# A change to a kernel

A Trainium2 kernel in raw Bass. Each change is traced through the code before it is run; then its result is given, and at the end why.

## The inputs

From the reference program:

~~~python
D_MODEL = 1024
BATCH = 1
SEQ = 512
DEPTH = 1
HEAD_DIM = 64
MIX_WIDTH = D_MODEL
DIFF_VDIM = 2 * HEAD_DIM
DIFF_HEADS = (MIX_WIDTH // 2) // DIFF_VDIM
SB_HEADS = (MIX_WIDTH // 2) // HEAD_DIM
DIFF_QK = DIFF_HEADS * 2 * HEAD_DIM
DIFF_V = DIFF_HEADS * DIFF_VDIM
SB_W = SB_HEADS * HEAD_DIM
IN_COLS = 2 * DIFF_QK + DIFF_V + 3 * SB_W
Q_BLOCK = 128
N_GROUPS = 4
EXPERTS_PER_GROUP = 8
TOP_K_IN_GROUP = 2
D_EXPERT = 256
N_MOD = 6
EPS = 1e-6
kernel_name = "hymba_diff_stickbreak_hmoe_block"
_drawn_inputs = setup_inputs
def setup_inputs(seed: int = 0) -> dict:
    key = jax.random.key(seed)
    ks = jax.random.split(key, 24)
    f32 = jnp.float32
    L, D, d = DEPTH, D_MODEL, HEAD_DIM
    G, E, F = N_GROUPS, EXPERTS_PER_GROUP, D_EXPERT
    nrm = lambda k, shape, s: jax.random.normal(k, shape, f32) * s
    return {
        "x": nrm(ks[0], (BATCH, SEQ, D), 1.0),
        "c": nrm(ks[1], (BATCH, D), 1.0),
        "w_ada": nrm(ks[2], (L, D, N_MOD * D), 0.5 * D ** -0.5),
        "b_ada": nrm(ks[3], (L, N_MOD * D), 0.02),
        "g_attn": 1.0 + nrm(ks[4], (L, D), 0.05),
        "w_in": nrm(ks[5], (L, D, IN_COLS), D ** -0.5),
        "q_norm_g": 1.0 + nrm(ks[6], (L, d), 0.05),
        "k_norm_g": 1.0 + nrm(ks[7], (L, d), 0.05),
        "lambda_q1": nrm(ks[8], (L, d), 0.1),
        "lambda_k1": nrm(ks[9], (L, d), 0.1),
        "lambda_q2": nrm(ks[10], (L, d), 0.1),
        "lambda_k2": nrm(ks[11], (L, d), 0.1),
        "diff_out_g": 1.0 + nrm(ks[12], (L, DIFF_VDIM), 0.05),
        "sb_out_g": 1.0 + nrm(ks[13], (L, d), 0.05),
        "w_out": nrm(ks[14], (L, MIX_WIDTH, D), MIX_WIDTH ** -0.5),
        "g_ffn": 1.0 + nrm(ks[15], (L, D), 0.05),
        "w_group": nrm(ks[16], (L, D, G), D ** -0.5),
        "b_group": nrm(ks[17], (L, G), 0.01),
        "w_erouter": nrm(ks[18], (L, G, D, E), D ** -0.5),
        "b_expert": nrm(ks[19], (L, G, E), 0.01),
        "w1": nrm(ks[20], (L, G, E, D, F), D ** -0.5),
        "w3": nrm(ks[21], (L, G, E, D, F), D ** -0.5),
        "w2": nrm(ks[22], (L, G, E, F, D), F ** -0.5),
    }
def setup_inputs(seed=0):
    import zlib
    import numpy as np
    out = dict(_drawn_inputs(seed))
    spreads = {}
    factors = {'g_attn': 3.439,
     'q_norm_g': 6.832,
     'k_norm_g': 7.317,
     'lambda_q1': 4.368,
     'lambda_k1': 8.0,
     'lambda_q2': 8.0,
     'diff_out_g': 5.338,
     'sb_out_g': 4.548,
     'g_ffn': 3.164,
     'b_group': 8.0,
     'b_expert': 8.0}
    for name, (base, spread) in spreads.items():
        noise = np.random.default_rng([zlib.crc32(name.encode()), seed]).standard_normal(out[name].shape)
        drawn = base * np.exp(spread * noise) if base else spread * noise
        out[name] = __import__('jax').numpy.asarray(drawn.astype(out[name].dtype))
    for name, factor in factors.items():
        out[name] = (out[name] * factor).astype(out[name].dtype)
    return out
~~~

## The kernel

This version passes the check below. Parts that the changes do not touch are left out, as marked.

~~~python
from contextlib import ExitStack
import concourse.bass as bass
from concourse import mybir
F32 = mybir.dt.float32
F32R = mybir.dt.float32r
BF16 = mybir.dt.bfloat16
I32 = mybir.dt.int32
ALU = mybir.AluOpType
ACT = mybir.ActivationFunctionType
X = mybir.AxisListType.X
P = 128
T = 512
D = 1024
NT = T // P
KD = D // P
HD = 64
# ... lines 17 to 25 left out
MAXOV = 2 * T // (C + 1)
# ... lines 27 to 34 left out
ZCOLS = 1280
XT_BANK = (2, 3, 4, 5, 6, 7, 1, 2)
def plan_jobs():
    head = [("qk", n) for n in range(8)] + [("v", t, 0) for t in range(NT)] + [("gate", 0, 0), ("gate", 0, 1)]
    steps = {s: [] for s in range(20)}
    halves = [(job, part) for job in [("sq", n) for n in range(4)] + [("sk", n) for n in range(4)]
              + [("v", n, 1) for n in range(NT)] for part in range(2)]
    for s in range(16):
        for _ in range(2 if s < 8 else 1):
            steps[s].append(halves.pop(0))
    steps[3].append((("col", 2), None))
    steps[7].append((("col", 3), None))
    steps[9] += [(("gate", 1, 0), None), (("shift_router",), None)]
    steps[11].append((("gate", 1, 1), None))
    ended = {s: [job for job, part in steps[s] if part != 0] for s in range(20)}
    order = head + [job for s in range(20) for job in ended[s]]
    return head, steps, ended, {j: n for n, j in enumerate(order)}
SHIFT_A, SCALE_A, GATE_A, SHIFT_F, SCALE_F, GATE_F = range(6)
DIFF_STEPS, STICK_0 = NT * DH + 2, NT * DH
STEPS = STICK_0 + SH + 4
def fin_step(f):
    return 4 * f + 5 if f < DH else STICK_0 + 2 * (f - DH) + 3
def plan_transposes():
    order = []
    for s in range(STEPS):
        if 1 <= s <= NT * DH:
            order.append(("unit", s - 1))
        order += [("fin", f) for f in range(2 * DH) if s == fin_step(f) + 2]
    return order, {w: n for n, w in enumerate(order)}
def plan_releases(job_no):
    freed, count = {}, [0, 0]
    for job, n in sorted(job_no.items(), key=lambda kv: kv[1]):
        if job[0] == "qk":
            freed[job] = ("qk", job[1] + 1)
# ... lines 69 to 72 left out
def hymba_block(nc, x, c, w_ada, b_ada, g_attn, w_in, q_norm_g, k_norm_g, lambda_q1, lambda_k1,
                lambda_q2, lambda_k2, diff_out_g, sb_out_g, w_out, g_ffn, w_group, b_group,
                w_erouter, b_expert, w1, w3, w2, out):
    head_jobs, step_parts, step_jobs, job_no = plan_jobs()
    job_at = {n: job for job, n in job_no.items()}
    T_order, T_no = plan_transposes()
    freed = plan_releases(job_no)
    xn_dram = nc.dram_tensor("xn_rows", (T, D), F32, kind="Internal").ap()
    y_dram = nc.dram_tensor("pair_rows", (2 * T, D), F32, kind="Internal").ap()
    with ExitStack() as ctx:
        def sb(name, shape, dt=F32):
            return ctx.enter_context(nc.sbuf_tensor(name, shape, dt))
        placed = {}
        def placed_sb(name, shape):
            placed[name] = (nc.sbuf_base + 31) // 32 * 32
            return sb(name, shape)
        def rounded(name, shape, over, column=0):
# ... lines 90 to 105 stand in the diff
        small = sb("small", [P, 296])
        router_row = sb("router_row", [1, 2, NR])
        tri_bf = sb("tri_bf", [P, P], BF16)
        ones_bf = sb("ones_bf", [P, P], BF16)
# ... lines 110 to 121 stand in the diff
        prob = work[:, 0:2048].rearrange("p (r m k) -> p r m k", r=2, m=2)
        probT = work[:, 2048:3072].rearrange("p (r k) -> p r k", r=2)
        sqb = work[:, 3072:4096].rearrange("p (r k) -> p r k", r=2)
        rqk = work[:, 0:1024].rearrange("p (r k) -> p r k", r=2)
        soft = work[:, 3072:3072 + 2 * ZCOLS].rearrange("p (r k) -> p r k", r=2)
        stick = work[:, 5632:5632 + 2 * ZCOLS].rearrange("p (r k) -> p r k", r=2)
        xnb = work[:, 0:2048].rearrange("p (r k) -> p r k", r=2)
        x2T = work[:, 2048:4096].rearrange("p (r k) -> p r k", r=2)
        onehot = work[:, 2048:3072].rearrange("p (c s) -> p c s", c=2 * NT)
# ... lines 131 to 136 left out
        hT_f = hT[:].rearrange("p a b -> p (a b)")
        qk_f = qkT[:].rearrange("p a b -> p (a b)")
        val_f = val[:].rearrange("p a b -> p (a b)")
        mix_f = mixT[:].rearrange("p a b -> p (a b)")
        slots = [
# ... lines 142 to 146 left out
            (alibi[:].rearrange("p a b -> p (a b)"), obuf[:].rearrange("p a b -> p (a b)"), stage[:, 2, 2048:4096]),
# ... lines 148 to 173 left out
        wpair = cols(8).rearrange("p (k t) -> p k t", k=2)
        rev = cols(8)
        e64 = cols(32)
        zero32 = cols(32)
        pair_id = cols(8)
        b_iota = cols(2 * NQOV)
        assert at[0] <= 296
        banks = ctx.enter_context(nc.psum_tensor("banks", [P, 8, 512], F32))
# ... lines 182 to 188 stand in the diff
        quarter_in = [sem("quarter_in0"), sem("quarter_in1")]
        scale_used = sem("scale_used")
        consts_ready, memset_ready = sem("consts_ready"), sem("memset_ready")
        silu_c, shift_used, ada_used = sem("silu_c"), sem("shift_used"), sem("ada_used")
        col_a, mod_a = sem("col_a"), sem("mod_a")
        xn_ready, xT_done = sem("xn_ready"), sem("xT_done")
        hT_raw, hT_hi_ready, hT_lo_dve, hT_lo_pool = (sem(n) for n in ("hT_raw", "hT_hi_ready", "hT_lo_dve", "hT_lo_pool"))
        w_hi_ready, w_split = sem("w_hi_ready"), sem("w_split")
        job_done = sem("job_done")
        bank_free = [sem("bank_free0"), sem("bank_free1")]
        qk_raw, sq_ready, norm_done, rqk_ready = sem("qk_raw"), sem("sq_ready"), sem("norm_done"), sem("rqk_ready")
        qk_dve = sem("qk_dve")
        alibi_ready, lam_ready = sem("alibi_ready"), sem("lam_ready")
        score_done, max_ready, exp_ready, prob_ready = (sem(n) for n in (
            "score_done", "max_ready", "exp_ready", "prob_ready"))
        T_done, probT_ready, pv_done = sem("T_done"), sem("probT_ready"), sem("pv_done")
        o_copied, o_sums, o_rstd, o_ready, mix_ready = (sem(n) for n in (
            "o_copied", "o_sums", "o_rstd", "o_ready", "mix_ready"))
        z_done, ln_ready, soft_raw, soft_ready, tri_done, stick_raw, stick_ready, spv_done = (sem(n) for n in (
            "z_done", "ln_ready", "soft_raw", "soft_ready", "tri_done", "stick_raw", "stick_ready", "spv_done"))
        y_done, y_scaled, x2_ready = sem("y_done"), sem("y_scaled"), sem("x2_ready")
        xnb_ready, xn_stored, fT_done, x2T_ready, logits_done = (sem(n) for n in (
            "xnb_ready", "xn_stored", "fT_done", "x2T_ready", "logits_done"))
        wrA_ready = sem("wrA_ready")
        g_exp_in, g_exp, d_in, d_exp = sem("g_exp_in"), sem("g_exp"), sem("d_in"), sem("d_exp")
        masks_ready, rank_done, onehot_ready, table_done, table_ready = (sem(n) for n in (
            "masks_ready", "rank_done", "onehot_ready", "table_done", "table_ready"))
        plan_ready = sem("plan_ready")
        w1_in, w3_in, w2_in = ([sem(f"w{k}_in{n}") for n in range(R)] for k in (1, 3, 2))
        rows_in = [sem("rows_in0"), sem("rows_in1")]
        rows_zero = sem("rows_zero")
        h1_done = sem("h1_done")
        eT_done, he_mul, heT_ready, h_done, silu_ready, ge_ready, geT_done, geT_ready, ye_done, ysb_ready = (
            sem(n) for n in ("eT_done", "he_mul", "heT_ready", "h_done", "silu_ready", "ge_ready", "geT_done",
                             "geT_ready", "ye_done", "ysb_ready"))
        y_stored = [sem("y_stored0"), sem("y_stored1")]
        pairs_in = [sem(f"pairs_in{n}") for n in range(NT)]
        fin_a, fin_b, fin_c, out_stored = sem("fin_a"), sem("fin_b"), sem("fin_c"), sem("out_stored")
        eps_ready, consts_dve, lam_exp = sem("eps_ready"), sem("consts_dve"), sem("lam_exp")
        act_chain, dve_chain, pool_chain = sem("act_chain"), sem("dve_chain"), sem("pool_chain")
        x_rows = x.rearrange("b (t p) d -> (b p) t d", p=P)
# ... lines 230 to 238 left out
        def piece(n):
            w = stage[:, n % 2, :].rearrange("p (k n) -> p k n", k=KD if n < 6 else 4)
            return w, piece_in[n % 2], 16 * (n // 2 + 1)
# ... lines 242 to 260 left out
        for g in range(G):
            params.append((wr_raw[:, KD * (G + g * EG):KD * (G + (g + 1) * EG)],
                           w_erouter[:, g].rearrange("l (p k) e -> (l p) (k e)", k=KD)))
        for n, v in enumerate((lambda_q1, lambda_k1, lambda_q2, lambda_k2)):
            params.append((lam_in[:, n, :], row(v)))
        for m in range(2):
            part = slice(m * HD, (m + 1) * HD)
            params.append((gqk[part, 0:1], q_norm_g.rearrange("l (p o) -> (l p) o", o=1)))
            params.append((gqk[part, 1:2], k_norm_g.rearrange("l (p o) -> (l p) o", o=1)))
            params.append((out_g[part, 1:2], sb_out_g.rearrange("l (p o) -> (l p) o", o=1)))
        N_PARAMS = len(params)
        def split_chunk(n):
            raw, arrived, value = piece(n // 4)
# ... lines 274 to 279 stand in the diff
        def _(sp):
            def ada_quarter(dst, v, i):
                sp.dma_start(dst[i // 2][:, 2 * (i % 2):2 * (i % 2) + 2, :],
                             ada_v[:, 2 * i:2 * i + 2, v * D:(v + 1) * D]).then_inc(first_in[4 * v + i], 16)
            for t in range(NT):
                sp.dma_start(xr[:, t, :], x_rows[:, t, :]).then_inc(x_in[t], 16)
            for i in range(4):
                ada_quarter(shift_w, SHIFT_A, i)
            for i in range(4):
                ada_quarter(scale_w, SCALE_A, i)
            for n in range(8):
# ... lines 291 to 294 left out
                if n >= 2:
                    sp.wait_ge(job_done, job_no[IN_LAST[n - 2]] + 1)
                dst, arrived, _ = piece(n)
                src = in_v[:, :, n * 512:(n + 1) * 512] if n < 6 else out_v[:, 4 * (n - 6):4 * (n - 6) + 4, :]
                sp.dma_start(dst, src).then_inc(arrived, 16)
# ... lines 300 to 303 left out
            def load_pair(e0, e1, place, up_free, down_free):
                sp.wait_ge(h1_done, up_free)
                sp.dma_start(slots[2 * place][0], w1_v[e0]).then_inc(w1_in[place], 16)
                sp.dma_start(slots[2 * place + 1][0], w1_v[e1]).then_inc(w1_in[place], 16)
                sp.wait_ge(h_done, up_free)
                sp.dma_start(slots[2 * place][1], w3_v[e0]).then_inc(w3_in[place], 16)
                sp.dma_start(slots[2 * place + 1][1], w3_v[e1]).then_inc(w3_in[place], 16)
                sp.wait_ge(ye_done, down_free)
# ... lines 312 to 317 stand in the diff
            load_expert(1, 1)
            load_expert(2, 2)
            sp.wait_ge(max_ready, NT * DH)
            sp.dma_start(slots[5][0], w1_v[5]).then_inc(w1_in[2], 16)
            sp.dma_start(w2_dst[5], w2_v[5]).then_inc(w2_in[2], 16)
            sp.wait_ge(y_done, 2 * NT)
            load_expert(3, 3)
            load_expert(4, 4)
# ... lines 326 to 345 left out
            for t in range(NT):
                sp.wait_ge(fin_c, t + 1)
                sp.dma_start(out_rows[:, t, :], xr[:, t, :]).then_inc(out_stored, 16)
# ... lines 349 to 351 left out
        def _(pool):
# ... lines 353 to 368 left out
            link(g.iota(ramp, pattern=[[-1, T]], base=3 * P, channel_multiplier=1))
            for h in range(DH):
                slope = 2.0 ** (-8.0 * (h + 1) / DH)
                link(g.tensor_scalar(alibi[:, h, :], ramp, -slope, None, ALU.mult))
                g.affine_select(out=alibi[:, h, :], in_=alibi[:, h, :], pattern=[[-1, T]], compare_op=ALU.is_ge,
                                fill=-1e30, base=3 * P, channel_multiplier=1).then_inc(alibi_ready, 1)
            link(g.iota(ramp[:, 0:P], pattern=[[1, P]], base=0, channel_multiplier=0))
            g.tensor_copy(slot_iota, ramp[:, 0:P]).then_inc(memset_ready, 1)
            link(g.iota(ints[:, 0:32], pattern=[[C, E]], base=0, channel_multiplier=0))
            g.tensor_copy(e64, ints[:, 0:32]).then_inc(memset_ready, 1)
            link(g.iota(ints[:, 32:32 + 2 * NQOV], pattern=[[1, 2 * NQOV]], base=0, channel_multiplier=0))
            g.tensor_copy(b_iota, ints[:, 32:32 + 2 * NQOV]).then_inc(memset_ready, 1)
            link(g.iota(ints[:, 72:80], pattern=[[-1, 8]], base=8, channel_multiplier=0))
            g.tensor_copy(rev, ints[:, 72:80]).then_inc(memset_ready, 1)
            link(g.iota(ints[:, 48:56], pattern=[[T, 2], [P, NT]], base=1, channel_multiplier=1))
# ... lines 384 to 389 stand in the diff
                    if n == 0:
                        pool.wait_ge(scale_used, KD // 2)
# ... lines 392 to 398 stand in the diff
                        g.tensor_copy(wr[:, :, G:NR].rearrange("p k (g e) -> p g k e", g=G),
                                      wr_raw[:, KD * G:].rearrange("p (g k e) -> p g k e", g=G, k=KD)).then_inc(wr_ready, 1)
                    if n >= 2:
                        pool.wait_ge(ada_used, n - 1)
                    g.dma_start(dst, ada_v[:, 2 * i:2 * i + 2, v * D:(v + 1) * D]).then_inc(arrived, 16)
            def mask_tiles(v, r, ready):
                v0 = v[:, r, :]
                a = v0[:, 0:1024].rearrange("p (b k) -> p b k", b=2)[:, :, 0:P]
                g.affine_select(out=a, in_=a, pattern=[[0, 2], [1, P]], compare_op=ALU.is_gt, fill=0.0,
                                base=0, channel_multiplier=-1)
                a = v0[:, 896:1152].rearrange("p (b k) -> p b k", b=2)
                g.affine_select(out=a, in_=a, pattern=[[0, 2], [1, P]], compare_op=ALU.is_gt, fill=0.0,
                                base=0, channel_multiplier=-1).then_inc(ready, 1)
            for n in range(SH + 1):
                if n < SH:
                    pool.wait_ge(soft_raw, n + 1)
                    mask_tiles(soft, n % 2, soft_ready)
# ... lines 416 to 421 stand in the diff
                g.tensor_tensor(xh, xh, obuf[:, w % 2, :], ALU.add).then_inc(x2_ready, 1)
            g.memset(rows, 0.0).then_inc(rows_zero, 1)
            pool.wait_ge(table_ready, 1)
            pool.wait_ge(xn_stored, 16 * NT)
            pool.wait_ge(rows_zero, 1)
            def gather(q, r):
                g.indirect_dma_start(rows[:, r, :], None, xn_dram,
                                     bass.IndirectOffsetOnAxis(ap=tables[:, 0, q:q + 1], axis=0),
                                     bounds_check=T - 1, oob_is_err=False).then_inc(rows_in[r], 16)
            def scatter(q, r):
                g.indirect_dma_start(y_dram, bass.IndirectOffsetOnAxis(ap=tables[:, 1, q:q + 1], axis=0),
                                     ysb[:, r, :], None,
                                     bounds_check=2 * T - 1, oob_is_err=False).then_inc(y_stored[r], 16)
# ... lines 435 to 453 left out
        def _(act):
# ... lines 455 to 467 left out
            for t in range(NT):
                act.wait_ge(x_in[t], 16)
                link(a.activation(hT_f[:, 0:D], xr[:, t, :], ACT.Square, accum_out=ssx[:, t:t + 1]))
                link(a.activation(rx[:, t:t + 1], ssx[:, t:t + 1], ACT.Ln, bias=eps, scale=1.0 / D))
                link(a.activation(rx[:, t:t + 1], rx[:, t:t + 1], ACT.Exp, scale=-0.5))
                a.activation(xn[:, t, :], xr[:, t, :], ACT.Copy, scale=rx[:, t:t + 1]).then_inc(xn_ready, 1)
            act.wait_ge(mod_a, 1)
            for k in range(KD):
                act.wait_ge(xT_done, k + 1)
                a.activation(hT[:, k, :], banks[:, XT_BANK[k], :], ACT.Identity,
                             bias=mod[:, 0, k:k + 1], scale=mod[:, 1, k:k + 1]).then_inc(hT_raw, 1)
            def w_round(n):
# ... lines 480 to 486 stand in the diff
            act.wait_ge(lam_ready, 1)
            a.activation(lam[:, 2:4], lam[:, 0:2], ACT.Exp).then_inc(lam_exp, 1)
            def qk_evac(n):
                act.wait_ge(job_done, n + 1)
                if n >= 2:
                    act.wait_ge(norm_done, n - 1)
                src = banks[:, job_no[("qk", n)] % 2, :]
                a.activation(sqb[:, n % 2, :], src, ACT.Square).then_inc(sq_ready, 1)
                a.activation(qkT[:, n, :], src, ACT.Copy).then_inc(qk_raw, 1)
# ... lines 496 to 501 left out
            def job_evac(job):
                n = job_no[job]
                src = banks[:, n % 2, :]
                if job[0] == "v":
                    act.wait_ge(job_done, n + 1)
                    a.activation(val[:, job[1], job[2] * 512:job[2] * 512 + 512], src, ACT.Copy).then_inc(bank_free[n % 2], 1)
                elif job[0] == "sq":
                    act.wait_ge(job_done, n + 1)
                    a.activation(qkT[:, 8 + job[1], :], src, ACT.Copy, scale=HD ** -0.5).then_inc(bank_free[n % 2], 1)
                elif job[0] == "sk":
                    act.wait_ge(job_done, n + 1)
                    a.activation(qkT[:, 12 + job[1], :], src, ACT.Copy).then_inc(bank_free[n % 2], 1)
            for n in range(8):
                if n >= 1:
                    w_round(n + 2)
                if n == 7:
                    w_round(10)
                    w_round(11)
# ... lines 520 to 543 left out
            def mix_evac(f):
                act.wait_ge(T_done, T_no[("fin", f)] + 1)
                if f == DH:
                    act.wait_ge(job_done, job_no[("gate", 1, 1)] + 1)
                a.activation(mixT[:, f, :], banks[:, 6, :], ACT.Copy,
# ... lines 549 to 554 left out
                link(a.activation(v, zps[n % 2][:, 0:ZCOLS], ACT.Abs))
                link(a.activation(v, v, ACT.Exp, scale=-1.0))
                a.activation(v, v, ACT.Ln, bias=1.0).then_inc(ln_ready, 1)
            def stick_exp(n):
                act.wait_ge(tri_done, n + 1)
                if n >= 2:
                    act.wait_ge(spv_done, n - 1)
                a.activation(stick[:, n % 2, :], zps[n % 2][:, 0:ZCOLS], ACT.Exp).then_inc(stick_raw, 1)
            for s in range(STEPS):
# ... lines 564 to 569 stand in the diff
                    exp_unit(s)
                n = s - STICK_0
                if 0 <= n < SH:
                    softplus_parts(n)
                for f in range(DH):
                    if s == fin_step(f):
                        out_rstd(f)
                    if s == fin_step(f) + 2:
                        mix_evac(f)
# ... lines 579 to 585 left out
            for t in range(NT):
                act.wait_ge(x2_ready, 2 * t + 2)
                link(a.activation(obuf[:, 2:4, :].rearrange("p a b -> p (a b)"), xr[:, t, :], ACT.Square,
                                  accum_out=ss2[:, t:t + 1]))
                link(a.activation(r2[:, t:t + 1], ss2[:, t:t + 1], ACT.Ln, bias=eps, scale=1.0 / D))
# ... lines 591 to 593 left out
                a.activation(xnb[:, t % 2, :].rearrange("p (k j) -> p k j", k=KD),
                             xr[:, t, :].rearrange("p (j k) -> p k j", k=KD), ACT.Copy,
# ... lines 596 to 620 left out
        def _(dve):
# ... lines 622 to 648 left out
            def ada_quarter(vec, i):
                if i == 0 and vec in (2, 3):
                    dve.wait_ge(col_a, 1)
                if i == 0 and vec == 4:
                    dve.wait_ge(job_done, job_no[("gate", 0, 1)] + 1)
                if i == 0 and vec == 5:
                    dve.wait_ge(job_done, job_no[("col", 2)] + 1)
                n, src, arrived, value = quarter(vec, i)
                dve.wait_ge(arrived, value)
# ... lines 658 to 665 left out
                                   op0=ALU.add, op1=ALU.mult).then_inc(mod_a, 1)
            dve.wait_ge(mod_a, 1)
            def w_rest(n):
                raw, hi, lo, _, _ = split_chunk(n)
                dve.wait_ge(w_hi_ready, n)
                v.tensor_tensor(lo, raw, hi.bitcast(F32), ALU.subtract).then_inc(w_split, 1)
            for k in range(KD):
                dve.wait_ge(hT_raw, k + 1)
# ... lines 674 to 680 stand in the diff
            for m in range(2):
                ins = v.tensor_tensor_reduce(out=work[:, 2048 + m * HD:2048 + (m + 1) * HD], in0=lam_in[:, 2 * m, :], in1=lam_in[:, 2 * m + 1, :],
                                             scale=1.0, scalar=0.0, op0=ALU.mult, op1=ALU.add,
                                             accum_out=lam[:, m:m + 1])
            ins.then_inc(lam_ready, 1)
            link(v.tensor_scalar(gqk[:, 0:1], gqk[:, 0:1], HD ** -0.5, None, ALU.mult))
            link(v.tensor_scalar(out_g[:, 0:1], out_g[:, 0:1], 1.0 - LAMBDA_INIT, None, ALU.mult))
            dve.wait_ge(lam_exp, 1)
            link(v.tensor_tensor(neglam, lam[:, 3:4], lam[:, 2:3], ALU.subtract))
            link(v.tensor_scalar(neglam, neglam, -LAMBDA_INIT, None, ALU.add))
            def qk_scale(n):
                dve.wait_ge(qk_raw, n + 1)
                dve.wait_ge(rqk_ready, n + 1)
                v.scalar_tensor_tensor(out=qkT[:, n, :], in0=qkT[:, n, :], scalar=gqk[:, n // 4:n // 4 + 1],
                                       in1=rqk[:, n % 2, :], op0=ALU.mult, op1=ALU.mult).then_inc(qk_dve, 1)
            for n in range(8):
                w_rest(n + 2)
                if n == 7:
                    w_rest(10)
                    w_rest(11)
# ... lines 701 to 704 left out
            def job_evac(job):
                n = job_no[job]
                src = banks[:, n % 2, :]
                if job[0] == "gate":
                    dve.wait_ge(gate_bias_in, 32)
                    dve.wait_ge(job_done, n + 1)
                    dst = gates[:, job[1], job[2] * 512:job[2] * 512 + 512]
                    v.tensor_tensor(dst, src, dst, ALU.add).then_inc(bank_free[n % 2], 1)
                elif job[0] == "col":
                    dve.wait_ge(job_done, n + 1)
# ... lines 715 to 717 left out
                    if w == 3:
                        link(v.scalar_tensor_tensor(out=mod[:, 3, :], in0=mod[:, 3, :], scalar=1.0,
                                                    in1=g_col[:, 1, :], op0=ALU.add, op1=ALU.mult))
                        dve.wait_ge(wr_ready, 1)
                        v.tensor_tensor(wrA[:], wr[:], mod[:, 3, :].unsqueeze(2).to_broadcast([P, KD, NR]),
                                        ALU.mult).then_inc(wrA_ready, 1)
                elif job[0] == "shift_router":
                    dve.wait_ge(job_done, n + 1)
# ... lines 726 to 729 left out
            def max_unit(u):
# ... lines 731 to 737 left out
                for m in range(2):
                    ins = v.tensor_tensor_reduce(out=prob[:, u % 2, m, 0:W], in0=banks[:, 2 + 2 * (u % 2) + m, 0:W],
                                                 in1=alibi[:, h, T - W:T], scale=1.0, scalar=-3e38,
# ... lines 741 to 753 left out
            def out_sums(f):
# ... lines 755 to 759 left out
                o = obuf[:, f % 2, :]
# ... lines 761 to 764 left out
                sq = obuf[:, 2 + f % 2, :]
                link(v.tensor_tensor(sq, o, o, ALU.mult))
                v.tensor_reduce(sso[:, f % 2, 0:n], sq.rearrange("p (g w) -> p g w", g=n), X,
                                ALU.add).then_inc(o_sums, 1)
            def out_scale(f):
# ... lines 770 to 772 left out
                v.tensor_tensor(obuf[:, 2 + f % 2, :].rearrange("p (g w) -> p g w", g=n),
                                obuf[:, f % 2, :].rearrange("p (g w) -> p g w", g=n),
                                ro[:, f % 2, 0:n].unsqueeze(2).to_broadcast([P, n, w]), ALU.mult).then_inc(o_ready, 1)
            def softplus(n):
                dve.wait_ge(ln_ready, n + 1)
                v.scalar_tensor_tensor(out=soft[:, n % 2, :], in0=zps[n % 2][:, 0:ZCOLS], scalar=0.0,
                                       in1=soft[:, n % 2, :], op0=ALU.max, op1=ALU.add).then_inc(soft_raw, 1)
            for s in range(STEPS):
# ... lines 781 to 786 stand in the diff
                    max_unit(s)
                if s < 8:
                    ada_quarter(SCALE_F + s // 4, s % 4)
                for f in range(DH):
                    if s == fin_step(f):
                        out_sums(f)
                    if s == fin_step(f) + 1:
                        out_scale(f)
# ... lines 795 to 805 left out
            for w in range(2 * NT):
# ... lines 807 to 811 left out
                v.tensor_tensor(obuf[:, w % 2, :], banks[:, w % 5, :], gates[:, 0, (w % 2) * 512:(w % 2) * 512 + 512],
# ... lines 813 to 817 left out
            xh = xr[:, NT - 1, 512:1024]
            v.tensor_tensor(xh, xh, obuf[:, (2 * NT - 1) % 2, :], ALU.add).then_inc(x2_ready, 1)
# ... lines 820 to 861 left out
            v.tensor_tensor(ge, lg[:, :, 0:G], b3(kmax, G), ALU.subtract).then_inc(g_exp_in, 1)
# ... lines 863 to 869 left out
            v.tensor_tensor(dlt, kmax, m1, ALU.subtract).then_inc(d_in, 1)
# ... lines 871 to 883 left out
            link(v.tensor_tensor(obase, incl, extra, ALU.subtract))
            link(v.tensor_scalar(obase, obase, float(E - 1), float(C), ALU.add, ALU.mult))
            v.tensor_tensor(obase, obase, e64, ALU.subtract)
# ... lines 887 to 917 left out
            link(v.tensor_scalar(free, found, float(T), float(-T), ALU.is_ge, ALU.mult))
# ... lines 919 to 974 left out
            for t in range(NT):
                dve.wait_ge(pairs_in[t], 16)
                v.scalar_tensor_tensor(out=xr[:, t, :], in0=fin_pair(t)[:, 0, :], scalar=wpair[:, 0, t:t + 1],
                                       in1=xr[:, t, :], op0=ALU.mult, op1=ALU.add).then_inc(fin_b, 1)
                dve.wait_ge(fin_b, t + 1)
                dve.wait_ge(fin_a, t + 1)
                v.tensor_tensor(xr[:, t, :], xr[:, t, :], fin_pair(t)[:, 1, :], ALU.add).then_inc(fin_c, 1)
        @block.tensor
        def _(pe):
            mm = nc.tensor.matmul
# ... lines 985 to 989 left out
            def column_sums(v, used):
                pe.wait_ge(used, KD)
                for k in range(KD):
                    ins = mm(banks[:, 0, 8 * v + k:8 * v + k + 1],
# ... lines 994 to 1004 left out
            pe.wait_ge(hT_raw, 1)
            for t in range(NT):
                ins = x_T(t, KD - 1)
            ins.then_inc(xT_done, 1)
            def wait_freed(job):
                which, value = freed[job]
                pe.wait_ge(qk_raw if which == "qk" else bank_free[which], value)
            def run(job, part=None):
                ks = range(KD) if part is None else range(part * KD // 2, (part + 1) * KD // 2)
                n = job_no[job]
                bank = banks[:, n % 2, :]
# ... lines 1016 to 1034 stand in the diff
                    ins = mm(bank, ones, acc[:, v % 2, job[2] * 512:job[2] * 512 + 512], start=True, stop=True)
                elif kind == "col":
                    v = job[1] + 1
                    pe.wait_ge(ada_used, 4 * (v - 1))
                    for k in range(KD):
                        ins = mm(bank[:, k:k + 1], acc[:, v % 2, :].rearrange("p (j k) -> p k j", k=KD)[:, k, :],
                                 ones[:, 0:1], start=(k == 0), stop=True, skip_group_check=True)
                elif kind == "shift_router":
                    wait_freed(("col", 2))
                    pe.wait_ge(wr_ready, 1)
                    for k in range(KD):
                        ins = mm(bank[0:1, 0:NR], mod[:, 2, k:k + 1], wr[:, k, :], start=(k == 0), stop=(k == KD - 1))
                if part != 0:
                    ins.then_inc(job_done, 1)
            def qk_norm(n):
                pe.wait_ge(sq_ready, n + 1)
# ... lines 1051 to 1083 stand in the diff
                h, i = u // NT, u % NT
                W = (i + 1) * P
                if u == 0:
                    pe.wait_ge(qk_dve, 8)
                    pe.wait_ge(rqk_ready, 8)
                if u >= 2:
                    pe.wait_ge(max_ready, u - 1)
                for m in range(2):
                    q = qkT[m * HD:(m + 1) * HD, h, i * P:(i + 1) * P]
                    k = qkT[m * HD:(m + 1) * HD, 4 + h, 0:W]
                    ins = mm(banks[:, 2 + 2 * (u % 2) + m, 0:W], q, k, start=True, stop=True)
                ins.then_inc(score_done, 1)
            def T_free(n):
                if n >= 1:
                    kind, w = T_order[n - 1]
                    pe.wait_ge(probT_ready if kind == "unit" else mix_ready, w + 1)
# ... lines 1100 to 1106 left out
            def pv(u):
# ... lines 1108 to 1114 left out
                for kb in range(i + 1):
                    ins = mm(banks[:, 7, i * P:(i + 1) * P], probT[:, u % 2, kb * P:(kb + 1) * P],
# ... lines 1117 to 1119 left out
            def fin_T(f):
                pe.wait_ge(o_ready, f + 1)
                T_free(T_no[("fin", f)])
                o = obuf[:, 2 + f % 2, :]
# ... lines 1124 to 1126 left out
            def stick_scores(n):
                pair, s = n // 2, n % 2
                if n == 0:
                    wait_freed(job_at[len(job_no) - 2])
                    wait_freed(job_at[len(job_no) - 1])
# ... lines 1132 to 1136 left out
                for kb in (0, 1, 3, 2):
                    W = T - kb * P
                    k = qkT[s * HD:(s + 1) * HD, 12 + pair, kb * P:(kb + 1) * P]
                    q = qkT[s * HD:(s + 1) * HD, 8 + pair, kb * P:T]
                    ins = mm(zps[n % 2][:, ZOFF[kb]:ZOFF[kb] + W], k, q, start=(kb != 3), stop=True,
                             skip_group_check=True)
                ins.then_inc(z_done, 1)
            def stick_sums(n):
                pe.wait_ge(soft_ready, n + 1)
                for kb in range(NT):
                    for j in range(kb, NT):
                        W = T - j * P
                        o = ZOFF[kb] + (j - kb) * P
                        ins = mm(zps[n % 2][:, o:o + W], negtri if j == kb else negones,
                                 soft[:, n % 2, ZOFF[j]:ZOFF[j] + W], start=False, stop=True, skip_group_check=True)
                ins.then_inc(tri_done, 1)
            def stick_pv(n):
# ... lines 1154 to 1157 left out
                for i in range(NT):
                    for kb in range(i + 1):
                        o = ZOFF[kb] + (i - kb) * P
                        ins = mm(banks[:, 7, i * P + s * HD:i * P + (s + 1) * HD], stick[:, n % 2, o:o + P],
# ... lines 1162 to 1164 left out
            def out_proj(w, ks=range(KD)):
                t, half = w // 2, w % 2
                if ks[0] == 0:
                    if w == 0:
                        for n in (6, 7):
                            _, arrived, value = piece(n)
                            pe.wait_ge(arrived, value)
                    if w <= 2:
                        pe.wait_ge(stick_raw, SH - 1)
                    elif w <= 4:
# ... lines 1175 to 1177 left out
                pe.wait_ge(mix_ready, ks[-1] + 1)
                for k in ks:
                    wv = piece(6 + k // 4)[0]
                    ins = mm(banks[:, w % 5, :], mixT[:, k, t * P:(t + 1) * P],
                             wv[:, k % 4, half * 512:(half + 1) * 512], start=(k == 0), stop=(k == KD - 1))
                if ks[-1] == KD - 1:
                    ins.then_inc(y_done, 1)
            for s in range(STEPS):
# ... lines 1186 to 1194 left out
                for job, part in step_parts.get(s, ()):
                    run(job, part)
# ... lines 1197 to 1214 left out
            def rows_T(t):
# ... lines 1216 to 1218 left out
                for k in range(KD):
                    ins = nc.tensor.transpose(banks[:, 6 + k // 4, (k % 4) * P:(k % 4 + 1) * P],
                                              xr[:, t, :].rearrange("p (j k) -> p k j", k=KD)[:, k, :], ident)
                ins.then_inc(fT_done, 1)
            def logits(t):
# ... lines 1224 to 1226 left out
                if t == 0:
                    mm(banks[:, 5, NT * NR:(NT + 1) * NR], ones[0:1, :], router_row[0:1, 1, :], start=True, stop=True,
                       skip_group_check=True)
                for k in range(KD):
                    ins = mm(banks[:, 5, t * NR:(t + 1) * NR], x2T[:, t % 2, k * P:(k + 1) * P], wrA[:, k, :],
# ... lines 1232 to 1246 left out
            for t in range(NT):
                for j in range(t + 1):
                    mm(banks[:, 0, t * E:(t + 1) * E], tri_bf[:] if j == t else ones_bf[:], masks[:, 2, j, :],
                       start=(t == 0), stop=(j == t), skip_group_check=True)
            for j in range(NT):
                ins = mm(banks[:, 0, NT * E:NT * E + E], ones_bf[:], masks[:, 2, j, :], start=False, stop=(j == NT - 1),
# ... lines 1253 to 1255 left out
            for n in range(2 * NT):
                ins = mm(banks[:, 1, 0:NCOL], onehot[:, n, :], rt[:, n * NCOL:(n + 1) * NCOL],
                         start=(n == 0), stop=(n == 2 * NT - 1))
            ins.then_inc(table_done, 1)
            def expert_T(n, arrived, r):
                pe.wait_ge(arrived[0], arrived[1])
# ... lines 1262 to 1267 left out
            def expert_h(n, place, value, r):
                pe.wait_ge(heT_ready, n)
                for up, arrived, ws in ((0, w1_in, w1s), (1, w3_in, w3s)):
                    pe.wait_ge(arrived[place], value)
                    for k in range(KD):
                        for half in range(2):
                            ins = mm(banks[half * C:(half + 1) * C, 2, up * F:(up + 1) * F],
# ... lines 1275 to 1282 left out
            def expert_y(n, n_free, place, value, r):
                pe.wait_ge(geT_ready, n)
                pe.wait_ge(w2_in[place], value)
                if n_free is not None:
                    pe.wait_ge(ysb_ready, n_free)
                for col in range(2):
                    for fc in range(FC):
                        for half in range(2):
                            ins = mm(banks[half * C:(half + 1) * C, 4 + 2 * r + col, :],
                                     geT[:, fc * P + half * C:fc * P + (half + 1) * C],
                                     w2s[2 * place + half][:, fc, col * 512:(col + 1) * 512],
                                     start=(fc == 0), stop=(fc == FC - 1))
                ins.then_inc(ye_done, 1)
            def pair(q, r, place, value, y_free, next_rows):
                if next_rows is not None:
                    expert_T(q + 1, next_rows, 1 - r)
                expert_h(q + 1, place, value, r)
                expert_geT(q + 1)
                expert_y(q + 1, q - 1 if y_free else None, place, value, r)
# ... lines 1302 to 1321 left out
def kernel(**inputs):
# ... lines 1323 to 1328 left out
    for name in _INS:
        a = _np.ascontiguousarray(inputs[name])
        arrays[f"in_{name}_dram"] = a
        args.append(nc.dram_tensor(f"in_{name}_dram", a.shape, _mybir.dt.from_np(a.dtype), kind="ExternalInput").ap())
    args.append(nc.dram_tensor("out_0_dram", (1, T, D), _mybir.dt.float32, kind="ExternalOutput").ap())
# ... lines 1334 to 1336 left out
~~~

## The check

Each version is built for the chip and then run in the instruction-level simulator with its race detector on. The run must end, and the outputs must be finite and agree with the reference within bounds. A version can fail by a data race, a semaphore race, a deadlock, NaN or inf, wrong values, a read of memory that it has not written, or a refusal by the build. The simulator fills memory that was never written with NaN and refuses most reads of bytes that still belong to an earlier tile.

## Change 1, to the kernel above

~~~diff
--- before.py
+++ after.py
@@ -90,16 +90,16 @@
             return nc.alloc_sbuf_tensor_at(name, shape, F32R, offset=placed[over] + 4 * column)
         def sem(name):
             return ctx.enter_context(nc.semaphore(name))
-        xr = sb("xr", [P, NT, D])
+        xr = placed_sb("xr", [P, NT, D])
         stage = placed_sb("stage", [P, 3, 4096])
-        hT = sb("hT", [P, KD, T])
-        qkT = placed_sb("qkT", [P, 16, T])
+        hT = placed_sb("hT", [P, KD, T])
+        qkT = sb("qkT", [P, 16, T])
         val = sb("val", [P, NT, 1024])
-        mixT = placed_sb("mixT", [P, KD, T])
+        mixT = sb("mixT", [P, KD, T])
         gates = sb("gates", [P, 2, D])
         alibi = sb("alibi", [P, DH, T])
         work = placed_sb("work", [P, 8192])
-        obuf = placed_sb("obuf", [P, 4, T])
+        obuf = sb("obuf", [P, 4, T])
         consts = sb("consts", [P, 6, P])
         wr = sb("wr", [P, KD, NR])
         wrA = sb("wrA", [P, KD, NR])
@@ -110,12 +110,10 @@
         tables = sb("tables", [P, 2, NCOL], I32)
         ints = sb("ints", [P, 96], I32)
         plan = sb("plan", [1, 2 * NQOV + 2], I32)
-        hT_hi = rounded("hT_hi", [P, KD, T], "qkT", 8 * T)
-        hT_lo_parts = [rounded("hT_lo0", [P, 4, T], "mixT"), rounded("hT_lo1", [P, 4, T], "obuf")]
+        hT_hi = rounded("hT_hi", [P, KD, T], "xr")
+        hT_lo = rounded("hT_lo", [P, KD, T], "hT")
         w_hi = rounded("w_hi", [P, KD, 512], "work", 4096)
         w_lo_parts = rounded("w_lo", [P, 2, 4096], "stage")
-        def hT_lo(k):
-            return hT_lo_parts[k // 4][:, k % 4, :]
         ident, negtri, negones, ones, halves, slot_iota = (consts[:, n, :] for n in range(6))
         acc = mixT[:, 4:8, :].rearrange("p (v a) t -> p v (a t)", v=2)
         xn = qkT[:, 0:8, :].rearrange("p (t a) c -> p t (a c)", t=NT)
@@ -182,7 +180,7 @@
         zps = [banks[:, 3 * r:3 * r + 3, :].rearrange("p b k -> p (b k)") for r in range(2)]
         x_in = [sem(f"x_in{t}") for t in range(NT)]
         c_in, params_in, gate_bias_in = sem("c_in"), sem("params_in"), sem("gate_bias_in")
-        wr_ready = sem("wr_ready")
+        wr_ready, x_again, w0_hi, w0_split = sem("wr_ready"), sem("x_again"), sem("w0_hi"), sem("w0_split")
         first_in = [sem(f"first_in{n}") for n in range(8)]
         mod_params_in = sem("mod_params_in")
         piece_in = [sem("piece_in0"), sem("piece_in1")]
@@ -274,6 +272,10 @@
             lo = w_lo_parts[:, (n // 4) % 2, :].rearrange("p (k n) -> p k n", k=KD)
             part = slice((n % 4) * P, (n % 4 + 1) * P)
             return raw[:, :, part], w_hi[:, :, part], lo[:, :, part], arrived, value
+        IN_JOBS = ([("qk", n) for n in range(8)] + [("v", t, 0) for t in range(NT)] + [("sq", n) for n in range(4)]
+                   + [("sk", n) for n in range(4)] + [("v", t, 1) for t in range(NT)])
+        def chunk_job(n):
+            return IN_JOBS[n // 4 * 4 + 3] if IN_JOBS[n][0] == "v" else IN_JOBS[n]
         IN_LAST = {0: ("qk", 3), 1: ("qk", 7), 2: ("v", 3, 0), 3: ("sq", 3), 4: ("sk", 3), 5: ("v", 3, 1)}
         block = ctx.enter_context(nc.Block())
         @block.sync
@@ -312,6 +314,7 @@
                 sp.dma_start(w2_dst[2 * place], w2_v[e0]).then_inc(w2_in[place], 16)
                 sp.dma_start(w2_dst[2 * place + 1], w2_v[e1]).then_inc(w2_in[place], 16)
             sp.wait_ge(job_done, job_no[("v", 3, 1)] + 1)
+            sp.dma_start(xr[:], x_rows).then_inc(x_again, 16)
             sp.wait_ge(ada_used, 16)
             load_expert(0, 0)
             sp.wait_ge(spv_done, SH)
@@ -384,6 +387,11 @@
             g.tensor_copy(pair_id, ints[:, 48:56]).then_inc(memset_ready, 1)
             for n, v in enumerate((GATE_A, GATE_F)):
                 g.dma_start(gates[:, n, :], row(b_ada[:, v * D:(v + 1) * D])).then_inc(gate_bias_in, 16)
+            raw, hi, lo, arrived, value = split_chunk(0)
+            pool.wait_ge(arrived, value)
+            g.tensor_copy(hi, raw).then_inc(w0_hi, 1)
+            pool.wait_ge(w0_hi, 1)
+            g.tensor_tensor(lo, raw, hi.bitcast(F32), ALU.subtract).then_inc(w0_split, 1)
             for v in range(GATE_A, GATE_F + 1):
                 for i in range(4):
                     n, dst, arrived, _ = quarter(v, i)
@@ -392,7 +400,7 @@
                     if n == 2:
                         for k in range(1, KD, 2):
                             pool.wait_ge(hT_hi_ready, k + 1)
-                            g.tensor_tensor(hT_lo(k), hT[:, k, :], hT_hi[:, k, :].bitcast(F32),
+                            g.tensor_tensor(hT_lo[:, k, :], hT[:, k, :], hT_hi[:, k, :].bitcast(F32),
                                             ALU.subtract).then_inc(hT_lo_pool, 1)
                         pool.wait_ge(params_in, 16 * N_PARAMS)
                         g.tensor_copy(wr[:, :, 0:G], wr_raw[:, 0:KD * G].rearrange("p (k g) -> p k g", g=G))
@@ -416,6 +424,7 @@
                 if n >= 1:
                     pool.wait_ge(stick_raw, n)
                     mask_tiles(stick, (n - 1) % 2, stick_ready)
+            pool.wait_ge(x_again, 16)
             for w in range(2 * NT - 1):
                 pool.wait_ge(y_scaled, w + 1)
                 xh = xr[:, w // 2, (w % 2) * 512:(w % 2) * 512 + 512]
@@ -480,7 +489,7 @@
                 raw, hi, _, arrived, value = split_chunk(n)
                 act.wait_ge(arrived, value)
                 if n >= 4:
-                    act.wait_ge(job_done, n - 3)
+                    act.wait_ge(job_done, job_no[chunk_job(n - 4)] + 1)
                 a.activation(hi, raw, ACT.Copy).then_inc(w_hi_ready, 1)
             w_round(1)
             w_round(2)
@@ -564,6 +573,10 @@
                 if 1 <= s < DIFF_STEPS:
                     for job in step_jobs.get(s - 1, ()):
                         job_evac(job)
+                if s == 0:
+                    w_round(12)
+                if s < 11:
+                    w_round(s + 13)
                 if 1 <= s <= NT * DH:
                     probT_evac(s - 1)
                 if s < NT * DH:
@@ -674,7 +687,7 @@
                 v.tensor_copy(hT_hi[:, k, :], hT[:, k, :]).then_inc(hT_hi_ready, 1)
                 if k % 2 == 0:
                     dve.wait_ge(hT_hi_ready, k + 1)
-                    v.tensor_tensor(hT_lo(k), hT[:, k, :], hT_hi[:, k, :].bitcast(F32),
+                    v.tensor_tensor(hT_lo[:, k, :], hT[:, k, :], hT_hi[:, k, :].bitcast(F32),
                                     ALU.subtract).then_inc(hT_lo_dve, 1)
             w_rest(1)
             dve.wait_ge(params_in, 16 * N_PARAMS)
@@ -781,6 +794,10 @@
                 if 1 <= s < DIFF_STEPS:
                     for job in step_jobs.get(s - 1, ()):
                         job_evac(job)
+                if s == 0:
+                    w_rest(12)
+                if s < 11:
+                    w_rest(s + 13)
                 if 1 <= s <= NT * DH:
                     combine_unit(s - 1)
                 if s < NT * DH:
@@ -1016,19 +1033,8 @@
                 if n >= 2 and part != 1:
                     wait_freed(job_at[n - 2])
                 kind = job[0]
-                if kind in ("qk", "sq", "sk"):
-                    n_in, ch = {"qk": (job[1] // 4, job[1] % 4), "sq": (3, job[1]), "sk": (4, job[1])}[kind]
-                    w, arrived, value = piece(n_in)
-                    pe.wait_ge(arrived, value)
-                    for k in ks:
-                        if n == 0:
-                            pe.wait_ge(hT_raw, k + 1)
-                        ins = mm(bank, w[:, k, ch * P:(ch + 1) * P], hT[:, k, :], start=(k == 0), stop=(k == KD - 1))
-                elif kind == "v":
-                    w, arrived, value = piece(2 if job[2] == 0 else 5)
-                    pe.wait_ge(arrived, value)
-                    for k in ks:
-                        ins = mm(bank, hT[:, k, job[1] * P:(job[1] + 1) * P], w[:, k, :], start=(k == 0), stop=(k == KD - 1))
+                if kind in ("qk", "sq", "sk", "v"):
+                    ins = project(job, bank, ks)
                 elif kind == "gate":
                     v = 2 if job[1] == 0 else 5
                     pe.wait_ge(ada_used, 4 * (v - 1))
@@ -1051,33 +1057,37 @@
                 if n >= 2:
                     pe.wait_ge(rqk_ready, n - 1)
                 mm(banks[:, 2 + n % 2, :], halves, sqb[:, n % 2, :], start=True, stop=True).then_inc(norm_done, 1)
-            def run_split(job):
-                n = job_no[job]
-                bank = banks[:, n % 2, :]
-                if n >= 2:
-                    wait_freed(job_at[n - 2])
-                pe.wait_ge(w_split, n if n < 8 else 11)
-                if n == 1:
+            def project(job, bank, ks):
+                c = IN_JOBS.index(job)
+                lo = w_lo_parts[:, c // 4 % 2, :].rearrange("p (k n) -> p k n", k=KD)
+                if job[0] == "v":
+                    pe.wait_ge(w_split, c // 4 * 4 + 3)
+                    part = slice(job[1] * P, (job[1] + 1) * P)
+                    for k in ks:
+                        mm(bank, hT_hi[:, k, part], w_hi[:, k, :], start=(k == 0), stop=False)
+                        mm(bank, hT_hi[:, k, part], lo[:, k, :], start=False, stop=False)
+                        ins = mm(bank, hT_lo[:, k, part], w_hi[:, k, :], start=False, stop=(k == KD - 1))
+                    return ins
+                part = slice((c % 4) * P, (c % 4 + 1) * P)
+                if c == 0:
+                    pe.wait_ge(w0_split, 1)
+                    for k in ks:
+                        pe.wait_ge(hT_hi_ready, k + 1)
+                        mm(bank, w_hi[:, k, part], hT_hi[:, k, :], start=(k == 0), stop=False)
+                        mm(bank, lo[:, k, part], hT_hi[:, k, :], start=False, stop=False)
                     pe.wait_ge(hT_lo_dve, KD // 2)
                     pe.wait_ge(hT_lo_pool, KD // 2)
-                lo = w_lo_parts[:, (2 if n >= 8 else n // 4) % 2, :].rearrange("p (k n) -> p k n", k=KD)
-                for k in range(KD):
-                    if job[0] == "qk":
-                        part = slice((n % 4) * P, (n % 4 + 1) * P)
-                        products = [(w_hi[:, k, part], hT_hi[:, k, :]), (w_hi[:, k, part], hT_lo(k)),
-                                    (lo[:, k, part], hT_hi[:, k, :])]
-                    else:
-                        part = slice(job[1] * P, (job[1] + 1) * P)
-                        products = [(hT_hi[:, k, part], w_hi[:, k, :]), (hT_hi[:, k, part], lo[:, k, :]),
-                                    (hT_lo(k)[:, part], w_hi[:, k, :])]
-                    for m, (still, moving) in enumerate(products):
-                        ins = mm(bank, still, moving, start=(k + m == 0), stop=(k == KD - 1 and m == 2))
-                ins.then_inc(job_done, 1)
+                    for k in ks:
+                        ins = mm(bank, w_hi[:, k, part], hT_lo[:, k, :], start=False, stop=(k == KD - 1))
+                    return ins
+                pe.wait_ge(w_split, c)
+                for k in ks:
+                    mm(bank, w_hi[:, k, part], hT_hi[:, k, :], start=(k == 0), stop=False)
+                    mm(bank, w_hi[:, k, part], hT_lo[:, k, :], start=False, stop=False)
+                    ins = mm(bank, lo[:, k, part], hT_hi[:, k, :], start=False, stop=(k == KD - 1))
+                return ins
             for i, job in enumerate(head_jobs):
-                if i == 0 or job[0] == "gate":
-                    run(job)
-                else:
-                    run_split(job)
+                run(job)
                 if 1 <= i <= 8:
                     qk_norm(i - 1)
             def scores(u):
~~~

### Trace

1. The hunks in order.
 - Buffers: `xr` and `hT` become placed; `qkT`, `mixT` and `obuf` lose that.
 - Aliases: `hT_hi` moves over `xr`, and `hT_lo` becomes one tensor over `hT`. `w_hi` (`work` columns 4096 to 8191) and `w_lo` (`stage` 0 and 1) stay.
 - Semaphores: `x_again`, `w0_hi` and `w0_split` are added.
 - `IN_JOBS` and `chunk_job` map 24 weight chunks to jobs.
 - SP reloads `xr` after job `("v", 3, 1)`.
 - Pool splits chunk 0 before the gate quarters, indexes `hT_lo[:, k, :]`, and waits on `x_again` before the residual adds.
 - ACT: `w_round` waits on the job of chunk n-4; `w_round(12)` and `w_round(s + 13)` join the step loop.
 - DVE: `hT_lo` indexing, with `w_rest(12)` and `w_rest(s + 13)` in the step loop.
 - PE: `run` calls `project` for qk, sq, sk and v jobs; `run_split` is removed.

2. Aliases. `xr` has 4*1024 = 4096 columns and `hT_hi` has 8*512 = 4096, so the sizes match.
 Can `hT_hi` overwrite x while ACT still reads it? DVE writes row k after `dve.wait_ge(hT_raw, k + 1)`. ACT increments `hT_raw` after PE's `xT_done`, and the transposes need the rows of `xn` that ACT made from `xr`. The chain of data orders the writes after the reads.
 `hT_lo[:, k, :]` replaces `hT[:, k, :]` in place. Its input `hT_hi[:, k, :]` is complete by `hT_hi_ready >= k + 1` on DVE for even k and on Pool for odd k. No printed projection reads raw `hT` any longer, since the raw-operand branches of `run` are gone. This closes.

3. Reloading x. `sp.wait_ge(job_done, job_no[("v", 3, 1)] + 1)` precedes the DMA, and that job is the last reader of `hT_hi`. Pool waits for 16 on `x_again`, the full count of one DMA, which by the Trainium skill's page "DMA: Bandwidth & Descriptors" means the data has landed.
 DVE's final add into `xr[:, NT - 1, 512:1024]` has no printed wait on `x_again`. It would be ordered through Pool's `x2_ready` if DVE waits for a freed `obuf` slot. That wait would stand in lines 807 to 811 or 813 to 817, which are left out. Open, with no finding.

4. Chunk 0 on Pool. `arrived` is piece 0's arrival, the copy increments `w0_hi`, Pool waits on it, and the subtraction increments `w0_split`. The read after write has its wait.
 Could `work[:, 4096:]` still hold startup data when Pool writes `w_hi`? The locations of `shift_w` and `scale_w` and the SP waits at 291 to 294 are left out. A possible overlap remains undecided.
 PE's first job waits for `w0_split`, then each `hT_hi_ready`, then `hT_lo_dve` and `hT_lo_pool` at 4. Pool makes its four rows at n == 2, before `pool.wait_ge(ada_used, n - 1)` of that trip. No loop with job 0 appears.
 Accumulation starts at k = 0 of the first product and stops at k = 7 of the last, so the group is whole.

5. Head chunks. Trips 0 to 7 of DVE give `w_rest(2)` to `w_rest(9)`, then 10 and 11; with `w_rest(1)` the count of `w_split` is 11. The ACT rounds match.
 `w_round(4)` waits on chunk 0's job, so `job_done >= 1`. `w_round(11)` waits on chunk 7, so `job_done >= 8`. Both equal the old n - 3.
 Head v jobs have c = 8 to 11 and wait for `w_split >= 11`, which the head supplies. This closes.

6. Reuse of `w_hi` in the steps. `w_round(12)` asks for `chunk_job(8)`, which is `("v", 3, 0)`, because a v job reads all four column parts. That is `job_done >= 12`, reached in the head. `w_round(16)` at s = 3 asks for sq 0, run in step 0. `w_round(23)` at s = 10 asks for chunk 19, sk 3, run in step 7. The overwrite guards are right.

7. Supply for sq and sk. The step lists take two halves a step for s < 8, so sq s runs in step s and sk s-4 in step s. Sq 0 needs `w_split >= 12`, from `w_rest(12)` at s = 0. Sq 3 at step 3 needs 15, produced at s = 2. Sk 3 at step 7 needs 19, produced at s = 6. These are met.

8. Supply for the second v jobs. Sixteen of the 24 halves are gone after step 7, so step 8 holds `(("v", 0, 1), 0)` and step 9 holds `(("v", 0, 1), 1)`.
 `IN_JOBS.index(("v", 0, 1))` is 8 + 4 + 4 + 4 = 20. `project` then runs `pe.wait_ge(w_split, c // 4 * 4 + 3)`, a wait for 23. It is met already in the first half, at PE step 8.
 The increments are one each for `w_rest(1)` to `w_rest(11)`, `w_rest(12)` at s = 0, and `w_rest(s + 13)` at s = 0 to 10. The count after s = 7 is 20, after s = 8 is 21, after s = 9 is 22, and only s = 10 gives 23.

9. Can ACT and DVE reach s = 10 with PE stopped in step 8? `ended[9]` is every job of step 9 whose part is not 0: `("v", 0, 1)`, `("gate", 1, 0)` and `("shift_router",)`.
 At s = 10 ACT first runs `for job in step_jobs.get(s - 1, ())`. For the v job that is `act.wait_ge(job_done, n + 1)`. Only after it stands `w_round(s + 13)`, here `w_round(23)`.
 The increment for that job comes at the end of its second half, since `if part != 0: ins.then_inc(job_done, 1)`. That half lies in PE step 9, behind the first half that waits for 23.
 DVE closes the same loop on its own: at s = 10 it runs `job_evac` of gate (1, 0), waiting on its `job_done`, before `w_rest(23)`. PE issues that gate job after both v halves.

10. Could another increment break the cycle? `w_split` is raised in `w_rest` alone among the printed lines, and `w_rest(23)` also needs `w_hi_ready >= 23`, which needs ACT's blocked `w_round(23)`. `job_done` can at most count the jobs before `("v", 0, 1)`, because PE increments in program order of its jobs. Left-out lines in the PE loop add waits or other matmuls around the printed `run(job, part)`; they cannot place the v matmuls before their own wait. The cycle is PE step 8 -> `w_split` 23 -> ACT and DVE s = 10 -> `job_done` of step 9 -> PE.

11. Weighing. The cycle depends on no timing and arises on every schedule. The early Pool write into `w_hi` and DVE's last add rest on unseen lines and are only possible races; the first could come earlier in the run. The aliases and the chunk reuse close. The forecast is a hang, with PE waiting in the first half of `("v", 0, 1)`.

Verdict before the run: it deadlocks (chance of passing: 4 in 100).

### Result

The version deadlocked.

~~~text
DeadlockException: Deadlock detected!
simulate(): machine quiescent with 49 timeline(s) still parked — deadlock:
  core 0 I-102: parked on SemWait { wait: SyncWait { sync_type: semaphore, id: 140, ant_name: Some("job_done"), wait_mode: sem_ge_imm, wait_value: Some(31), wait_reg: None }, receive_overhead_ns: 0 }
  core 0 I-1639: parked on SemWait { wait: SyncWait { sync_type: semaphore, id: 150, ant_name: Some("score_done"), wait_mode: sem_ge_imm, wait_value: Some(10), wait_reg: None }, receive_overhead_ns: 11 }
  core 0 I-2864: parked on SemWait { wait: SyncWait { sync_type: semaphore, id: 139, ant_name: Some("w_split"), wait_mode: sem_ge_imm, wait_value: Some(23), wait_reg: None }, receive_overhead_ns: 29 }
~~~

## Trying a fix

Step 8 found it: `w_split` 23 is PE's wait in `project` for `("v", 0, 1)`. `score_done` 10 is likely DVE's wait for unit 9, so the loop closes one step before step 9's account. `job_done` 31 is SP's wait for `("v", 3, 1)`, a consequence.

~~~diff
--- before.py
+++ after.py
@@ -576,6 +576,9 @@
                 if s == 0:
                     w_round(12)
-                if s < 11:
+                if s < 8:
                     w_round(s + 13)
+                if s == 8:
+                    for ch in range(21, 24):
+                        w_round(ch)
                 if 1 <= s <= NT * DH:
                     probT_evac(s - 1)
@@ -797,6 +800,9 @@
                 if s == 0:
                     w_rest(12)
-                if s < 11:
+                if s < 8:
                     w_rest(s + 13)
+                if s == 8:
+                    for ch in range(21, 24):
+                        w_rest(ch)
                 if 1 <= s <= NT * DH:
                     combine_unit(s - 1)
~~~

At s = 8 both engines finish chunks 21 to 23, so `w_split` reaches 23 for PE step 8. The reuse guards ask for sk 1, sk 2 and sk 3, all done by PE step 7, and piece 5 needs only sq 3, so no new cycle appears. Left-out PE order, Pool's early write into `w_hi` and DVE's last residual add could still hide a fault, but the first run passed the head without one. Chance of passing: 84 in 100.

The patched version passed the check.

The run confirms the printed order: at s = 8 the guards for chunks 21 to 23 need PE step 7 at most. The patched version was not run on a chip. It cures the cycle and gives up spreading those three chunks over s = 8 to 10. For "piece 5 needs only sq 3" the printed job waits bear it out, but other SP waits could stand in the left-out lines. The wait line behind the reading of `score_done` and lines 291 to 294 were guessed at.

## Why change 1 failed

The rule, from the code: a value waited for must come from an instruction that is not behind that wait, either on the same engine or through the waits of other engines. Before the change, `run` fed the sq, sk and second v jobs from the raw `w` and `hT`, with waits for the arrival of the piece but none for `w_split`, so PE needed no split from later steps of ACT and DVE. A chip would hang too (not run); the Trainium skill's page "Debugging Trainium Hangs" lists unsatisfiable semaphore waits as a cause.

The trace in hindsight. The forecast was right. Step 8 decided it; its counts 20, 21, 22 and 23 hold. Step 10 likely misplaces the stop: "PE step 8 -> `w_split` 23 -> ACT and DVE s = 10 -> `job_done` of step 9 -> PE". If DVE stops in `max_unit(9)`, it never reaches the `job_evac` waits that step 9 traces. The wait lines of `max_unit` and the place where PE calls `scores(u)` are left out, but the body of `scores(u)` and the order of DVE's step loop are printed.

Steps 3 and 4 left two possible races open over left-out lines. The patched version keeps both places unchanged and passed the race detector, which settles them for the simulator only.

To carry over. When a consumer comes to need a count from a producer spread over loop steps, compare the step of the first wait with the step of the needed increment, and check every cross-engine wait the producer meets in between, score hand-offs included.
